# A change to a kernel

A Trainium2 kernel in raw Bass. Each change is traced through the code before it is run; then its result is given, and at the end why.

## The inputs

From the reference program:

~~~python
D_MODEL = 1024
BATCH = 1
SEQ = 512
DEPTH = 2
DEC_BATCH = 8
DEC_SEQ = 1
PAST_LEN = 4096
PAGE_SIZE = 128
N_EVEN = (DEPTH + 1) // 2
N_ODD = DEPTH // 2
EPS = 1e-6
A_HEADS = 4
A_WIDTH = D_MODEL // 2
A_DK = A_WIDTH // A_HEADS
A_DV = A_DK
A_CONV = 4
A_CHUNK = 64
B_HEAD = 64
B_WIDTH = D_MODEL // 2
B_HEADS = B_WIDTH // B_HEAD
B_LORA_W = 64
B_LORA_A = 64
B_LORA_G = 128
B_SHIFT_WIDTH = 3 * B_WIDTH + B_LORA_W + B_LORA_A + B_LORA_G
B_LN_EPS = 64e-5
EVEN_PROJ = 4 * A_WIDTH + 2 * A_HEADS + B_SHIFT_WIDTH
C_DK = 128
C_DV = 128
C_HEADS = D_MODEL // C_DK
C_WIDTH = C_HEADS * C_DK
C_CHUNK = 32
P_HEADS = 8
P_NKEYS = 128
P_NEXPERTS = P_NKEYS * P_NKEYS
P_DKEY = 256
P_TOPK = 16
P_BLOCK = 64
kernel_name = 'hybrid_mlstm_rwkv7_hgrn2_peer_step'
~~~

The reference program's inputs, by name, type and shape:

~~~text
x_prompt: float32 [1, 512, 1024]
x_sample: float32 [8, 1, 1024]
c_prompt: float32 [1, 1024]
c_sample: float32 [8, 1024]
state_mlstm_C: float32 [1, 8, 4, 128, 128]
state_mlstm_n: float32 [1, 8, 4, 128]
state_mlstm_m: float32 [1, 8, 4]
state_mlstm_conv: float32 [1, 8, 3, 1024]
state_rwkv_S: float32 [1, 8, 8, 64, 64]
state_rwkv_shift: float32 [1, 8, 1, 1792]
state_hgrn_S: float32 [1, 8, 8, 128, 128]
norm_mix_g: float32 [2, 1024]
norm_ffn_g: float32 [2, 1024]
norm_final_g: float32 [1024]
ada_w: float32 [2, 1024, 6144]
ada_b: float32 [2, 6144]
even_w_in: float32 [1, 1024, 3848]
even_w_out: float32 [1, 1024, 1024]
mlstm_conv_w: float32 [1, 4, 1024]
mlstm_conv_b: float32 [1, 1024]
mlstm_gate_b: float32 [1, 8]
mlstm_norm_g: float32 [1, 512]
rwkv_mu: float32 [1, 1792]
rwkv_w0: float32 [1, 512]
rwkv_w2: float32 [1, 64, 512]
rwkv_a0: float32 [1, 512]
rwkv_a2: float32 [1, 64, 512]
rwkv_g2: float32 [1, 128, 512]
rwkv_k_k: float32 [1, 512]
rwkv_k_a: float32 [1, 512]
rwkv_r_k: float32 [1, 512]
rwkv_ln_g: float32 [1, 512]
rwkv_ln_b: float32 [1, 512]
odd_w_in: float32 [1, 1024, 4096]
odd_w_out: float32 [1, 1024, 1024]
hgrn_lb_logits: float32 [1, 1024]
hgrn_norm_g: float32 [1, 128]
peer_w_q: float32 [2, 1024, 2048]
peer_keys: float32 [2, 8, 2, 128, 128]
peer_u: float32 [2, 16384, 1024]
peer_v: float32 [2, 16384, 1024]
~~~

## The kernel

This version passes the check below. Parts that the changes do not touch are left out, as marked.

~~~python
from contextlib import ExitStack
import numpy as np
import concourse.bass as bass
from concourse import mybir
from concourse.alu_op_type import AluOpType as ALU
ACT = mybir.ActivationFunctionType
AX = mybir.AxisListType.X
F32 = mybir.dt.float32
F32R = mybir.dt.float32r
U32 = mybir.dt.uint32
P = 128
D = 1024
DT = D // P
T = 512
TT = T // P
B = 8
N = T + B
HALF = (0, 256, N)
NB = 9
LAYERS = 2
EPS = 1e-6
AH, AW = 4, 512
BH, BD, BW = 8, 64, 512
CH = 8
PBT = 14
LN_EPS = 64e-5
NK, NH, TOPK = 128, 8, 16
RING = 3
# ... lines 29 to 31 left out
        self.sem = s.ctx.enter_context(s.nc.semaphore(name))
        self.base = 0
    def at(self, n):
        return self.base + n
    def close(self, n):
        self.base += n
class Chain(Signal):
    def link(self, eng, ins):
        self.base += 1
        ins.then_inc(self.sem, 1)
        eng.wait_ge(self.sem, self.base)
# ... lines 43 to 50 left out
        for i, (at, size) in enumerate(self.free):
# ... lines 52 to 63 left out
        for at, n in self.free:
# ... lines 65 to 72 left out
    def take(self, *shapes):
        taken = [self.arena.take(shape) for shape in shapes]
        self.places += taken
        return taken[0][0] if len(taken) == 1 else [ap for ap, _ in taken]
# ... lines 77 to 85 left out
def tiles_stage(s, groups, banks=1, blocks=(), kt=DT, ahead=None, begin=None, loaded=0):
    nc = s.nc
    slots = 8 // banks
    place = []
    count = {"act": 0, "dve": 0}
    for _, _, who, _ in groups:
# ... lines 92 to 94 left out
    through = [max([i + 1 for i, g in enumerate(groups) if g[0] == b]) for b in range(len(blocks))]
# ... lines 96 to 101 left out
            def _(pool):
                begin.pool(pool)
        @block.sync
        def _(sp):
            if begin is not None:
                begin.sp(sp)
            for b in range(loaded, len(blocks)):
                if b >= RING:
                    sp.wait_ge(s.filled.sem, s.filled.at(through[b - RING]))
                load_block(s, sp, b, blocks[b])
            if ahead is not None:
                ahead(sp)
# ... lines 114 to 128 left out
        def _(act):
            if begin is not None:
                begin.act(act)
            for i, (_, _, who, drain) in enumerate(groups):
                if who == "act":
                    act.wait_ge(s.filled.sem, s.filled.at(i + 1))
                    drain(nc.scalar, slot(i)).then_inc(s.act_drained.sem, 1)
        @block.vector
        def _(dve):
            if begin is not None:
                begin.dve(dve)
            for i, (_, _, who, drain) in enumerate(groups):
                if who == "dve":
                    dve.wait_ge(s.filled.sem, s.filled.at(i + 1))
                    drain(nc.vector, slot(i)).then_inc(s.dve_drained.sem, 1)
# ... lines 144 to 148 left out
def copy(eng, nc, out, in_):
    return nc.scalar.copy(out, in_) if eng is nc.scalar else nc.vector.tensor_copy(out, in_)
# ... lines 151 to 174 left out
        for src, at in pieces:
# ... lines 176 to 179 left out
def other(i):
    return "dve" if i % 2 == 0 else "act"
ROWS = {}
# ... lines 183 to 192 left out
        at = 0
# ... lines 194 to 199 left out
def load_rows(s, mods):
    nc, io = s.nc, s.io
    rows, xtok = s.rows, s.xtok
    def put(name, src, at=0):
        tile, first, _ = ROWS[name]
# ... lines 205 to 220 left out
    first = [(xtok[:, i, :], io["x_prompt"][0, i * P:(i + 1) * P, :]) for i in range(TT)]
# ... lines 222 to 233 left out
        def keep(out, pattern, base, mult, op, in_=o, fill=0.0):
# ... lines 235 to 259 left out
    begin.dve, begin.pool, begin.sp, begin.act, begin.pe = dve_first, masks, load_x, load_rest, x_there
    groups = []
    for k in range(DT):
        groups.append(transposes(s, [(xtok[:, i, k * P:(k + 1) * P], i * P) for i in range(TT)], "dve",
                                 lambda eng, ps, k=k: copy(eng, nc, s.x[:, k, 0:T], ps[:, 0:T])))
# ... lines 265 to 276 left out
    tiles_stage(s, groups, begin=begin)
# ... lines 278 to 280 left out
def col(s, name, i=0, n=1):
    tile, first, _ = ROWS[name]
    return s.cols[:, tile, first + i:first + i + n]
# ... lines 284 to 287 left out
        self.s, self.layer, self.first, self.count = s, layer, first, last - first
        self.ring, self.rows, self.slots = ring, rows, ring.shape[1]
        self.made = [pair[0] for pair in banks]
        self.turned = [pair[1] for pair in banks]
# ... lines 292 to 317 left out
        if self.turned[i] in self.turned[:i]:
# ... lines 319 to 345 left out
    def close(self):
        s = self.s
        for sem in (s.mod_made, s.mod_kept, s.mod_turned, s.mod_done):
            sem.close(self.count)
        for slot in range(self.slots):
            s.mod_loaded[slot].close(16 * len(range(slot, self.count, self.slots)))
def mix_norm(s, layer, blocks, mods=None):
    nc = s.nc
    ps, x, h = s.ps, s.x, s.h
    s.mod = s.mods[layer]
    gain, shift, scale = col(s, "mix_g", layer * DT, DT), mod_part(s, 0), mod_part(s, 1)
    parts = (slice(0, HALF[1]), slice(HALF[1], N))
    widths = (HALF[1], N - HALF[1])
    units = range(mods.count) if mods else ()
    with nc.Block() as block:
        @block.sync
        def _(sp):
            for i in range(FRONT_MODS, mods.count if mods else 0):
                mods.load(sp, i)
            load_blocks(s, sp, blocks[0:RING])
        @block.scalar
        def _(act):
            a = nc.scalar
            if mods:
                a.activation(s.sc[:], col(s, "c", 0, 72).rearrange("p (b k) -> p k b", k=DT), ACT.Silu).then_inc(
                    s.c_ready.sem, 1)
            for k in range(DT):
                a.activation(h[:, k, :], x[:, k, :], ACT.Square).then_inc(s.sq_ready.sem, 1)
            act.wait_ge(s.sum_ready.sem, s.sum_ready.at(1))
            act.wait_ge(s.root_ready.sem, s.root_ready.at(1))
            for j in range(2):
                ins = a.activation(s.rstd[:, parts[j]], ps[:, j, 0:widths[j]], ACT.Sqrt, bias=s.small[:, 0:1], scale=1.0 / D)
            ins.then_inc(s.root_ready.sem, 1)
            if mods:
                mods.on_act(act, units)
            act.wait_ge(s.gain_ready.sem, s.gain_ready.at(1))
            for k in range(0, DT, 2):
                act.wait_ge(s.xn_ready.sem, s.xn_ready.at(k + 1))
                a.activation(h[:, k, 0:T], h[:, k, 0:T], ACT.Identity, bias=shift[:, k, 0:1], scale=s.modA[:, k, 0:1])
        @block.tensor
# ... lines 386 to 395 stand in the diff
        @block.vector
        def _(dve):
# ... lines 398 to 403 stand in the diff
                v.tensor_tensor(h[:, k, :], x[:, k, :], s.rstd[:], ALU.mult).then_inc(s.xn_ready.sem, 1)
            if mods:
                dve.wait_ge(s.mod_done.sem, s.mod_done.at(mods.count))
            v.scalar_tensor_tensor(s.modA[:], scale, 1.0, gain.unsqueeze(2).to_broadcast([P, DT, NB]),
                                   ALU.add, ALU.mult).then_inc(s.gain_ready.sem, 1)
            dve.wait_ge(s.gain_ready.sem, s.gain_ready.at(1))
            dve.wait_ge(s.xn_ready.sem, s.xn_ready.at(DT))
            for k in range(1, DT, 2):
                v.tensor_scalar(h[:, k, 0:T], h[:, k, 0:T], s.modA[:, k, 0:1], shift[:, k, 0:1], ALU.mult, ALU.add)
            link(v.tensor_tensor(h[:, :, T:N], h[:, :, T:N], s.modA[:, :, 1:NB], ALU.mult))
            v.tensor_tensor(h[:, :, T:N], h[:, :, T:N], shift[:, :, 1:NB], ALU.add)
# ... lines 415 to 466 stand in the diff
    edges = [0, 512, 1024, 1536, 2048, 2056] + [2056 + 512 * i for i in range(1, 4)] + [3848]
    return [s.io["even_w_in"][0][:, a:z] for a, z in zip(edges[:-1], edges[1:])]
def even_projection(s, e):
    nc = s.nc
    blocks = even_blocks(s)
    groups = []
    def qk_drain(k):
        def drain(eng, ps):
# ... lines 475 to 478 left out
    def pb_drain(k):
        def drain(eng, ps):
# ... lines 481 to 483 left out
    def o_drain(k):
        def drain(eng, ps):
# ... lines 486 to 488 left out
    for k in range(8):
        groups.append(feature_tile(s, k // 4, (k % 4) * P, P, s.h, other(k), qk_drain(k)))
    for t in range(TT + 1):
        n = P if t < TT else B
        groups.append(token_tile(s, 2, t, s.h, 0, 512, other(t),
                                 lambda eng, ps, t=t, n=n: copy(eng, nc, e.v[0:n, t, :], ps[0:n, 0, :])))
    for k in range(4):
        groups.append(feature_tile(s, 3, k * P, P, s.h, "act", o_drain(k)))
    for g in range(2):
        groups.append(feature_tile(s, 4, 4 * g, 4, s.h, "dve", to_columns(s, e.gates[:, g, :])))
    for k in range(PBT):
        groups.append(feature_tile(s, 5 + k // 4, (k % 4) * P, P, s.h, other(k), pb_drain(k)))
# ... lines 501 to 505 left out
    begin.sp = begin.act = begin.pe = lambda engine: None
    tiles_stage(s, groups, banks=2, blocks=blocks, ahead=lambda sp: [e.mods.load(sp, i) for i in range(3)],
                loaded=RING, begin=begin)
    s.zeroed.close(1)
MIX_MODS = 12
def even_mix(s, e):
    nc = s.nc
    with nc.Block() as block:
        @block.vector
        def _(dve):
# ... lines 516 to 537 left out
            shift = col(s, "shift_s", 0, 112).rearrange("p (b k) -> p k b", k=PBT)
# ... lines 539 to 549 left out
        def _(sp):
            for i in range(3, MIX_MODS + 3):
                e.mods.load(sp, i)
        @block.tensor
        def _(pe):
            e.mods.on_pe(pe, range(MIX_MODS))
        @block.scalar
        def _(act):
            e.mods.on_act(act, range(5))
            for k in range(8):
                act.wait_ge(s.step_dve.sem, s.step_dve.at(k + 1))
                nc.scalar.activation(e.qkc[:, k, :], e.qkc[:, k, :], ACT.Silu).then_inc(s.step_act.sem, 1)
            e.mods.on_act(act, range(5, MIX_MODS))
# ... lines 563 to 570 left out
        def _(act):
            act.wait_ge(s.step_dve.sem, s.step_dve.at(1))
            nc.scalar.activation(rw[:, 0, :], rw[:, 0, :], ACT.Exp, scale=-1.0).then_inc(s.step_act.sem, 1)
            act.wait_ge(s.step_act.sem, s.step_act.at(1))
            nc.scalar.activation(rw[:, 0, :], rw[:, 0, :], ACT.Ln, bias=1.0).then_inc(s.step_act.sem, 1)
            e.mods.on_act(act, range(MIX_MODS, e.mods.count))
        @block.tensor
        def _(pe):
            e.mods.on_pe(pe, range(MIX_MODS, e.mods.count))
# ... lines 580 to 608 left out
        def _(sp):
            for i in range(MIX_MODS + 3, e.mods.count):
                e.mods.load(sp, i)
            sp.wait_ge(s.dve_chain.sem, s.dve_chain.base)
            with nc.allow_non_contiguous_dma("a few stabilisers"):
                sp.dma_start(s.out[4].rearrange("o b h -> h (o b)"), e.m_out[:, 0:1]).then_inc(s.stored.sem, 16)
                sp.dma_start(s.out[11].rearrange("o b h -> h (o b)"), e.m_out[:, 1:1 + B]).then_inc(s.stored.sem, 16)
# ... lines 616 to 621 left out
    ps, rw = s.ps, e.rw
    heads = lambda ap: ap.rearrange("p (h t) -> p h t", h=AH)
    at = lambda h: slice(h * P, (h + 1) * P)
# ... lines 625 to 777 left out
        def _(sp):
            sp.wait_ge(s.ml_carried.sem, s.ml_carried.at(TT))
            sp.dma_start(s.out[2].rearrange("o b h k v -> k (o b h) v"), e.C[:, TT - 1]).then_inc(s.stored.sem, 16)
            sp.wait_ge(s.stored.sem, s.stored.at(16))
    s.stored.close(16)
    for sem in (s.ml_rows, s.ml_counted):
        sem.close(1)
    s.ml_asked.close(TT - 1)
    for sem in (s.ml_sums, s.ml_masked, s.ml_scored, s.ml_exped, s.ml_keyed, s.ml_outer, s.ml_carried, s.ml_read,
                s.ml_inverse, s.ml_spread, s.ml_kept, s.ml_done):
# ... lines 788 to 790 left out
    ps = s.ps
    with nc.Block() as block:
        @block.sync
        def _(sp):
            for b in range(B):
                sp.dma_start(e.Cs[:, b * AH:(b + 1) * AH, :],
                             s.io["state_mlstm_C"][0, b].rearrange("h k v -> k h v")).then_inc(s.loaded.sem, 16)
            sp.wait_ge(s.step_dve.sem, s.step_dve.at(B + 1))
            for b in range(B):
                sp.dma_start(s.out[9][0, b].rearrange("h k v -> k h v"), e.Cs[:, b * AH:(b + 1) * AH, :]).then_inc(s.stored.sem, 16)
            sp.wait_ge(s.stored.sem, s.stored.at(16 * B))
        @block.gpsimd
        def _(pool):
            block_masks(s, pool, e.bd, (16, 32, 64))
# ... lines 805 to 824 left out
        def _(act):
            act.wait_ge(s.step_pe.sem, s.step_pe.at(1))
            nc.scalar.activation(e.sv[:, 0:3, :], ps[:, 0, 0:3 * AH * B].rearrange("p (a b) -> p a b", a=3),
                                 ACT.Exp).then_inc(s.step_act.sem, 1)
# ... lines 829 to 866 left out
def head_norm(s, buf, heads, gains, gate, sq, pick, blocks=()):
    nc = s.nc
    ps = s.ps
    half = lambda j: slice(HALF[j], HALF[j + 1])
# ... lines 871 to 874 left out
        def _(sp):
            load_blocks(s, sp, blocks)
# ... lines 877 to 932 left out
def residual_projection(s, weight, part, kt=DT):
# ... lines 934 to 944 left out
    groups = [feature_tile(s, k // 4, (k % 4) * P, P, s.h, "dve", drain_of(k), kt) for k in range(DT)]
    tiles_stage(s, groups, banks=2, blocks=blocks, loaded=2)
    with nc.Block() as block:
        @block.vector
        def _(dve):
            nc.vector.tensor_tensor(s.x[:, :, T:N], s.x[:, :, T:N], s.tmp8[:], ALU.add)
def block_masks(s, pool, bd, sizes):
    nc = s.nc
    link = lambda ins: s.pool_chain.link(pool, ins)
    for i, n in enumerate(sizes):
        o = bd[:, i, :].rearrange("p (a b) -> p a b", b=n)
        ones = s.ones[:].rearrange("p (a b) -> p a b", b=n)
        link(nc.gpsimd.affine_select(out=o, in_=ones, pattern=[[-n, P // n], [0, n]], base=0,
                                     channel_multiplier=1, compare_op=ALU.is_ge, fill=0.0))
        ins = nc.gpsimd.affine_select(out=o, in_=o, pattern=[[n, P // n], [0, n]], base=n - 1,
                                      channel_multiplier=-1, compare_op=ALU.is_ge, fill=0.0)
# ... lines 961 to 963 left out
    link = lambda ins: s.dve_chain.link(dve, ins)
# ... lines 965 to 972 left out
    for i, (big, small) in enumerate(((b32, b16), (b64, b32))):
# ... lines 974 to 990 left out
    io = s.io
    xb = e.xb
    ps = s.ps
    r, kb, vb = xb[:, 0:4, :], xb[:, 4:8, :], xb[:, 8:12, :]
    half = lambda j: slice(HALF[j], HALF[j + 1])
# ... lines 996 to 1001 left out
        for i, (_, _, n, dst) in enumerate(e.stores):
# ... lines 1003 to 1020 left out
    begin.sp, begin.act, begin.pe, begin.dve, begin.pool = loads, curves, lora_there, squares, cleared
# ... lines 1022 to 1035 left out
    tiles_stage(s, [lora(k, which) for k, which in (
        (0, 1), (0, 2), (1, 1), (1, 2), (2, 1), (2, 2), (3, 1), (3, 2), (0, 0), (1, 0), (2, 0), (3, 0))], banks=2, begin=begin)
# ... lines 1038 to 1074 left out
        def _(act):
            for j in range(2):
                act.wait_ge(s.step_dve.sem, s.step_dve.at(1 + j))
                nc.scalar.activation(roots[:, half(j)], roots[:, half(j)], ACT.Sqrt).then_inc(s.step_act.sem, 1)
# ... lines 1079 to 1114 left out
    ps, xb = s.ps, e.xb
# ... lines 1116 to 1134 left out
        def _(act):
            nc.scalar.activation(e.ldx[:, :, T:N], e.ld[:, :, T:N], ACT.Exp).then_inc(s.step_act.sem, 1)
            for b in range(B):
                act.dma_start(e.S[64:P, b], state(b, 1)).then_inc(s.state_loaded[b].sem, 16)
        @block.gpsimd
        def _(pool):
            for i in range(5):
                nc.gpsimd.memset(e.rows[:, i, :], 0.0).then_inc(s.zeroed.sem, 1)
# ... lines 1143 to 1200 left out
        def _(sp):
            for i in range(2, e.mods.count):
                e.mods.load(sp, i)
        @block.tensor
        def _(pe):
            e.mods.on_pe(pe, range(e.mods.count))
# ... lines 1207 to 1229 left out
        def _(act):
            act.wait_ge(s.step_dve.sem, s.step_dve.at(1))
            nc.scalar.activation(e.t1[:, :, 0:T], e.cum[:], ACT.Exp).then_inc(s.step_act.sem, 1)
            nc.scalar.activation(e.t2[:, :, 0:T], e.cum[:], ACT.Exp, scale=-1.0).then_inc(s.step_act.sem, 1)
            nc.scalar.activation(e.ld[:, :, 0:T], e.ld[:, :, 0:T], ACT.Exp).then_inc(s.step_act.sem, 1)
            e.mods.on_act(act, range(e.mods.count))
# ... lines 1236 to 1241 left out
    ps, xb = s.ps, e.xb
    chunk_rows = (slice(0, 64), slice(64, P))
    heads = [(i % 2, 64 * (i // 2)) for i in range(4)]
    def place(x, blk):
        return slice(2 * x, 2 * x + 2), slice(blk * P, (blk + 1) * P), slice(2 * blk, 2 * blk + 2)
    def parts(x):
        own = State()
        half = lambda buf: buf[:, x]
# ... lines 1250 to 1255 left out
        mm, b = nc.tensor.matmul, 4 * x
# ... lines 1257 to 1493 left out
        first, second = stream(engine, 0), stream(engine, 1)
# ... lines 1495 to 1499 left out
        def _(pe):
            alternate(products, pe)
        @block.vector
        def _(dve):
            alternate(sums, dve)
        @block.scalar
        def _(act):
            alternate(copies, act)
# ... lines 1508 to 1513 left out
    ps, xb = s.ps, e.xb
# ... lines 1515 to 1552 left out
        def _(sp):
            for i in range(3):
                e.mods.load(sp, i)
            sp.wait_ge(s.step_dve.sem, s.step_dve.at(10))
            sp.dma_start(s.out[6][0, 0].rearrange("h v k -> v h k"), e.Zout[:]).then_inc(s.stored.sem, 16)
            sp.wait_ge(s.stored.sem, s.stored.at(16))
# ... lines 1559 to 1561 left out
def rwkv_output(s, e):
    nc = s.nc
    ps = s.ps
    half = lambda j: slice(HALF[j], HALF[j + 1])
    wide = lambda j: HALF[j + 1] - HALF[j]
    roots, bank = s.rs2[0:BH, 0, :], lambda k: (6, 4)[k % 2]
    with nc.Block() as block:
        @block.sync
        def _(sp):
            for i in range(3, e.mods.count):
                e.mods.load(sp, i)
            load_blocks(s, sp, column_blocks(s.io["even_w_out"][0]))
# ... lines 1574 to 1601 left out
        def _(act):
# ... lines 1603 to 1607 left out
            for j in range(2):
                nc.scalar.activation(roots[:, half(j)], ps[0:BH, 4 + j, 0:wide(j)], ACT.Sqrt, bias=s.small[0:BH, 1:2],
                                     scale=1.0 / BD).then_inc(s.step_act.sem, 1)
# ... lines 1611 to 1642 left out
def rwkv(s, e):
    four = [P, 4, N]
# ... lines 1645 to 1652 left out
    e.S, e.rows, e.sprod, e.sa = e.take([P, B, 4, 64], [P, 5, 512], [P, 4, 64], [P, 4])
# ... lines 1654 to 1660 left out
    half = [P, 2, 4, 64]
# ... lines 1662 to 1679 left out
GJ = 8
# ... lines 1681 to 1687 left out
def turn_u(s, q, dve, n):
# ... lines 1689 to 1694 left out
    s.nc.vector.transpose(q.uT[:, n % 2].rearrange("p k (b e) -> p k b e", b=4),
                          q.u[:, slot, :, n % TJ, :].rearrange("p b (k i) -> p k b i", i=32)).then_inc(q.turned.sem, 1)
def high_u(s, q, act, n):
    act.wait_ge(q.turned.sem, q.turned.at(n + 1))
    if n >= 3:
        act.wait_ge(q.hidden_sum.sem, q.hidden_sum.at(n - 2))
    s.nc.scalar.copy(q.uTs[:, n % 3, 0], q.uT[:, n % 2]).then_inc(q.u_high.sem, 1)
# ... lines 1702 to 1712 left out
def peer_start(s, q, layer):
    nc = s.nc
    ps, x, h = s.ps, s.x, s.h
    w = s.io["peer_w_q"][layer]
    gain, shift, scale = col(s, "ffn_g", layer * DT, DT), mod_part(s, 3), mod_part(s, 4)
    left, right = slice(0, HALF[1]), slice(HALF[1], N)
    widths = (HALF[1], N - HALF[1])
    bank = lambda k: 2 * (k % 2)
    with nc.Block() as block:
        @block.sync
        def _(sp):
# ... lines 1724 to 1729 left out
            for head in range(NH):
                sp.dma_start(q.keys[:, 2 * head:2 * head + 2, :],
# ... lines 1732 to 1738 stand in the diff
                                 h[32 * r:32 * r + 32, 2 * quarter:2 * quarter + 2, 0:T]).then_inc(q.h_turned.sem, 16)
            sp.wait_ge(q.hrow_kept.sem, q.hrow_kept.at(1))
# ... lines 1741 to 1756 left out
        def _(pe):
            mm = nc.tensor.matmul
            def scores(k):
# ... lines 1760 to 1774 left out
                    pe.wait_ge(q.hrow_kept.sem, q.hrow_kept.at(1))
                ins = mm(ps[0:B, 6 + group % 2, (k % 4) * P:(k % 4 + 1) * P], q.qT[:, k % 2, T:N], q.keysT[:, k, :],
# ... lines 1777 to 1794 stand in the diff
                    pe.wait_ge(q.wq_loaded[b % WQ].sem, q.wq_loaded[b % WQ].at(16 * (b // WQ + 1)))
                if k >= 2:
# ... lines 1797 to 1802 stand in the diff
                ins.then_inc(q.asked.sem, 1)
                if k == 0:
                    pe.wait_ge(q.keys_kept.sem, q.keys_kept.at(4))
                    for d in range(DT):
                        ins = nc.tensor.transpose(ps[0:B, 6 + d // 4, (d % 4) * P:(d % 4 + 1) * P], h[:, d, T:N],
                                                  s.ident[:])
# ... lines 1809 to 1812 left out
        @block.scalar
        def _(act):
# ... lines 1815 to 1829 stand in the diff
                    halves = ps[:, 4, :].rearrange("p (a t k) -> p a t k", a=2, t=2)
                    a.copy(q.scores[:, :, k, :], halves[:, 0])
                    if k >= 4:
                        act.wait_ge(q.sc_stored[k % 4].sem, q.sc_stored[k % 4].at(16 * (k // 4)))
                    a.copy(q.sc[:, k % 4], halves[:, 1]).then_inc(q.sc_act.sem, 1)
                if k % 4 == 3:
# ... lines 1836 to 1839 left out
                    a.copy(q.ssc[:, group % 2], ps[0:B, 6 + group % 2, :]).then_inc(q.ss_kept.sem, 1)
            for k in range(HC):
                act.wait_ge(q.asked.sem, q.asked.at(k + 1))
                a.copy(q.qT[:, k % 2, left], ps[:, bank(k), 0:widths[0]]).then_inc(q.q_act.sem, 1)
                if k:
                    keep(k - 1)
                if 4 <= k < 8:
                    if k == 4:
                        act.wait_ge(q.h_turned.sem, q.h_turned.at(16 * 16))
                    for d in (2 * k - 8, 2 * k - 7):
                        a.copy(q.hs[:, 0, d, :], q.hp[:, d, :]).then_inc(q.hs_high.sem, 1)
# ... lines 1851 to 1854 left out
        def _(dve):
            v = nc.vector
            link = lambda ins: s.dve_chain.link(dve, ins)
# ... lines 1858 to 1868 stand in the diff
                dve.wait_ge(q.keys_made.sem, q.keys_made.at(g + 1))
                v.tensor_copy(q.keysT[:, 4 * g:4 * g + 4, :],
# ... lines 1871 to 1878 left out
            for k in range(HC):
                dve.wait_ge(q.asked.sem, q.asked.at(k + 1))
                v.tensor_copy(q.qT[:, k % 2, right], ps[:, bank(k) + 1, 0:widths[1]]).then_inc(q.q_dve.sem, 1)
# ... lines 1882 to 1895 left out
            keep(HC - 1)
        @block.gpsimd
# ... lines 1898 to 1904 stand in the diff
        sem.close(n)
    for i in range(WQ):
        q.wq_loaded[i].close(16 * HC // 2 // WQ)
def top16_rows(s, dve, vals, idx, src, work, rows):
    v = s.nc.vector
    link = lambda ins: s.dve_chain.link(dve, ins)
# ... lines 1911 to 1934 left out
def peer_hidden(s, q, layer):
    nc = s.nc
    ps = s.ps
# ... lines 1938 to 1949 left out
    def routing(dve):
        v = nc.vector
        link = lambda ins: s.dve_chain.link(dve, ins)
# ... lines 1953 to 1967 left out
        def sample_routing():
            n = B * NH
            dve.wait_ge(q.sc_loaded[0].sem, q.sc_loaded[0].at(32))
            top, topi, topf, gate = q.top[0:n, 0:2], q.topi[0:n, 0:2], q.topf[0:n, 0:2], q.gate[0:n, 0:1]
# ... lines 1972 to 1999 left out
        def sample_sums():
            n = B * NH
            gate = q.gate[0:n, 0:1]
# ... lines 2003 to 2044 left out
        for t in range(TT):
# ... lines 2046 to 2054 left out
            four = [P, NH, TOPK, TOPK]
# ... lines 2056 to 2100 left out
        sums = sample_sums()
# ... lines 2102 to 2118 left out
        group, part = k // 4, (k // 4) % 2
# ... lines 2120 to 2319 left out
    for sem, n in ((q.turned, NK), (q.u_high, NK), (q.u_ready, NK), (q.hidden_sum, NK), (q.gelu_ready, NK),
                   (q.onehot, QUADS), (q.weighed, QUADS), (q.gates_made, QUADS), (q.gates_copied, QUADS), (q.picks, TT), (q.picks_turned, TT),
                   (q.chosen, TT), (q.shifted, TT + 1), (q.exped, TT + 1), (q.routed, TT + 1), (q.s_picked, 1), (q.s_stored, 32),
                   (q.s_turned, 32), (q.s_dotted, B), (q.s_gelu, 1), (q.s_weighted, 1), (q.s_summed, B), (q.s_flat, 1),
                   (q.s_columns, 1)):
# ... lines 2325 to 2338 left out
def load_gates(s, q, sp, group):
    part = group % 2
    sp.dma_start(q.g[:, part], s.gate_dram[group]).then_inc(q.g_loaded[part].sem, 16)
# ... lines 2342 to 2347 left out
def high_v(s, q, act, n):
# ... lines 2349 to 2351 left out
    if n >= 3:
        act.wait_ge(q.out_sum.sem, q.out_sum.at(n - 2))
    s.nc.scalar.copy(q.vs[n % 3][:, 0], q.v[slot][:, n % TJ, :]).then_inc(q.v_high.sem, 1)
# ... lines 2355 to 2359 left out
def gate_rows(s, q, dve, n):
    part = (n // GJ) % 2
    dve.wait_ge(q.hid_loaded[n % 4].sem, q.hid_loaded[n % 4].at(16 * (n // 4 + 1)))
    if n % GJ == 0:
        dve.wait_ge(q.g_loaded[part].sem, q.g_loaded[part].at(16 * (n // (2 * GJ) + 1)))
    if n >= 2:
        dve.wait_ge(q.w_ready.sem, q.w_ready.at(n - 1))
    s.nc.vector.tensor_tensor(q.w[n % 2], q.hid_in[:, n % 4], q.g[:, part, :, n % GJ], ALU.mult).then_inc(q.gated.sem, 1)
def high_w(s, q, act, n):
    act.wait_ge(q.gated.sem, q.gated.at(n + 1))
    s.nc.scalar.copy(q.ws[n % 3][:, 0], q.w[n % 2]).then_inc(q.w_high.sem, 1)
# ... lines 2371 to 2374 left out
def peer_outputs(s, q, layer):
    nc = s.nc
    ps = s.ps
    f32 = lambda ap: ap.bitcast(F32)
    with nc.Block() as block:
# ... lines 2380 to 2393 left out
        def _(act):
            for n in range(1, NK):
                high_v(s, q, act, n)
                high_w(s, q, act, n)
        @block.gpsimd
        def _(pool):
            for n in range(1, NK):
                low_v(s, q, pool, n)
        @block.vector
        def _(dve):
# ... lines 2404 to 2414 stand in the diff
                pe.wait_ge(q.v_ready.sem, q.v_ready.at(n + 1))
                pe.wait_ge(q.w_ready.sem, q.w_ready.at(n + 1))
                for o in range(DT):
                    for vp, wp in ((0, 0), (0, 1), (1, 0)):
                        ins = nc.tensor.matmul(ps[:, o, :], q.vs[n % 3][:, vp, o * P:(o + 1) * P], q.ws[n % 3][:, wp],
                                               start=n == 0 and (vp, wp) == (0, 0), stop=n == NK - 1 and vp == 1)
                ins.then_inc(q.out_sum.sem, 1)
    for sem in (q.v_high, q.v_ready, q.gated, q.w_high, q.w_ready, q.out_sum):
        sem.close(NK)
# ... lines 2424 to 2486 left out
LEVELS = (64, 32, 16, 8, 4, 2, 1)
def odd_projection(s, o):
    nc = s.nc
    w = s.io["odd_w_in"][0]
    groups = []
# ... lines 2492 to 2500 left out
    for half in range(2):
        for t in range(TT + 1):
            n = P if t < TT else B
            groups.append(token_tile(s, 4 + half, t, s.h, 0, 512, "dve",
                                     lambda eng, ps, t=t, n=n, half=half: copy(
# ... lines 2506 to 2516 left out
    begin.sp = begin.act = begin.pe = lambda engine: None
    tiles_stage(s, groups, banks=2, blocks=column_blocks(w), begin=begin, loaded=RING,
                ahead=lambda sp: [o.mods.load(sp, i) for i in range(2)])
# ... lines 2520 to 2527 left out
        def _(sp):
            for i in range(2, 10):
                o.mods.load(sp, i)
                if i >= 6:
                    for b in (2 * i - 12, 2 * i - 11):
                        sp.dma_start(o.S8[:, b], s.io["state_hgrn_S"][0, b].rearrange("h k v -> k h v")).then_inc(
                            s.state_loaded[b].sem, 16)
        @block.tensor
        def _(pe):
            o.mods.on_pe(pe, range(8))
        @block.scalar
        def _(act):
            nc.scalar.activation(o.k[:], o.k[:], ACT.Sigmoid).then_inc(s.step_act.sem, 1)
            act.wait_ge(s.step_dve.sem, s.step_dve.at(1))
            nc.scalar.activation(lbw[:, 0, :], lbw[:, 0, :], ACT.Exp).then_inc(s.step_act.sem, 1)
            o.mods.on_act(act, range(3))
            act.wait_ge(s.step_dve.sem, s.step_dve.at(2))
            nc.scalar.activation(o.b[:], o.b[:], ACT.Ln).then_inc(s.step_act.sem, 1)
            o.mods.on_act(act, range(3, 8))
# ... lines 2547 to 2572 left out
    ps = s.ps
# ... lines 2574 to 2576 left out
        def _(sp):
            for i in (10, 11):
                o.mods.load(sp, i)
            for b in range(B):
                sp.wait_ge(s.step_dve.sem, s.step_dve.at(2 * b + 3))
                sp.dma_start(s.out[15][0, b].rearrange("h k v -> k h v"), o.S8[:, b]).then_inc(s.stored.sem, 16)
            sp.wait_ge(s.stored.sem, s.stored.at(16 * B))
# ... lines 2584 to 2613 left out
        def _(act):
            o.mods.on_act(act, range(8, 12))
            act.wait_ge(s.step_pe.sem, s.step_pe.at(B + 1))
            for j in range(2):
                ins = nc.scalar.copy(o.so[:, wide(j)], ps[0:B, 4 + j, :])
            ins.then_inc(s.step_act.sem, 1)
# ... lines 2620 to 2643 left out
def hgrn_masks(s, o, dve):
    v = s.nc.vector
    link = lambda ins: s.dve_chain.link(dve, ins)
    dve.wait_ge(s.block_made.sem, s.block_made.at(len(LEVELS) - 1))
    for i in range(len(LEVELS)):
        big = s.ones[:] if i == 0 else o.bd[:, i - 1, :]
        small = s.ident[:] if i == len(LEVELS) - 1 else o.bd[:, i, :]
# ... lines 2651 to 2655 left out
def hgrn_prompt(s, o):
    nc = s.nc
    ps = s.ps
# ... lines 2659 to 2661 left out
    four = lambda ap: ap.rearrange("p (h t) -> p h t", h=4)
    part = lambda buf, u: buf[:, 4 * units[u][1]:4 * units[u][1] + 4, units[u][0] * P:(units[u][0] + 1) * P]
# ... lines 2664 to 2666 left out
    with nc.Block() as block:
# ... lines 2668 to 2734 left out
        def _(pe):
            mm = nc.tensor.matmul
            at = lambda h, a=0, z=P: slice(h * P + a, h * P + z)
            for u in range(len(units)):
# ... lines 2739 to 2745 left out
                for j in range(SCORES):
# ... lines 2747 to 2750 left out
                    if i < NL:
                        pe.wait_ge(o.scaled.sem, o.scaled.at(SUBS * u + 2 + i))
# ... lines 2753 to 2776 left out
                ins.then_inc(o.summed.sem, 1)
        @block.sync
        def _(sp):
            sp.wait_ge(o.carried.sem, o.carried.at(len(units)))
            sp.dma_start(s.out[8][0, 0].rearrange("h k v -> k h v"), o.S[:]).then_inc(s.stored.sem, 16)
            sp.wait_ge(s.stored.sem, s.stored.at(16))
    s.stored.close(16)
def odd_layer(s, o):
    s.wring = s.bufs.take([P, RING, DT, 512])
    mix_norm(s, 1, column_blocks(s.io["odd_w_in"][0]))
    o.apart, o.decayed, o.scaled, o.scored = s.ml_spread, s.ml_exped, s.ml_inverse, s.ml_scored
    o.masked, o.turned, o.keyed, o.valued = s.ml_masked, s.ml_read, s.ml_keyed, s.ml_outer
    o.summed, o.carried, o.drained = s.ml_sums, s.ml_carried, s.ml_done
# ... lines 2790 to 2792 left out
    wmod, rows = o.take([P, 2, DT, MU], [NB, 2, MU])
# ... lines 2794 to 2805 left out
    o.A, o.S = o.take([P, 2, 4, P], [P, CH, P])
# ... lines 2807 to 2810 left out
    head_norm(s, s.h, CH, lambda k: col(s, "hnorm", 0), o.g, o.sq, o.pick, column_blocks(s.io["odd_w_out"][0]))
    o.give()
    residual_projection(s, s.io["odd_w_out"][0], 2)
# ... lines 2814 to 2837 stand in the diff
    v = s.nc.vector
    with s.nc.Block() as block:
        @block.vector
        def _(dve):
            h = e.hist
            v.tensor_copy(h[:, 0:24].rearrange("p (j k) -> p k j", j=3), e.qk[:, :, T:T + 3])
            for j in range(3):
                v.tensor_copy(h[:, 24:216].rearrange("p (b j k) -> p j k b", b=B, j=3)[:, j], e.qk_s[:, :, :, j + 1])
            v.tensor_copy(h[:, 216:230], e.pb[:, :, T])
            v.tensor_copy(h[:, 230:342].rearrange("p (b k) -> p k b", b=B), e.pb[:, :, 1 + T:1 + N])
def even_layer(s, e):
# ... lines 2849 to 2860 left out
    four = [P, TT, AH, P]
# ... lines 2862 to 2874 left out
    rows = lambda i: s.out[i].rearrange("o b j (k p) -> (o b j k) p", p=P)
# ... lines 2876 to 2879 left out
    tiles_stage(s, [transposes(s, [(src[:, a:a + n], 0)], "dve",
                               lambda eng, ps, i=i, n=n: s.nc.vector.tensor_copy(e.rows_out[0:n, i, :], ps[0:n, 0:P]))
# ... lines 2882 to 2886 left out
def build(nc, io, out):
    with ExitStack() as ctx:
        s = State()
        s.nc, s.ctx, s.io, s.out = nc, ctx, io, out
# ... lines 2891 to 2893 left out
        s.filled = Signal(s, "filled")
        s.act_drained = Signal(s, "act_drained")
        s.dve_drained = Signal(s, "dve_drained")
        s.consts = Signal(s, "consts")
        s.loaded = Signal(s, "loaded")
        s.x_loaded = Signal(s, "x_loaded")
        s.stored = Signal(s, "stored")
        s.sq_ready = Signal(s, "sq_ready")
        s.sum_ready = Signal(s, "sum_ready")
        s.root_ready = Signal(s, "root_ready")
        s.state_loaded = [Signal(s, f"state_loaded{b}") for b in range(B)]
        s.rows_made = Signal(s, "rows_made")
        s.rows_kept = Signal(s, "rows_kept")
# ... lines 2907 to 2910 left out
        s.xn_ready = Signal(s, "xn_ready")
        s.gain_ready = Signal(s, "gain_ready")
# ... lines 2913 to 2917 left out
        s.ml_sums = Signal(s, "ml_sums")
# ... lines 2919 to 2926 left out
        s.ml_spread = Signal(s, "ml_spread")
        s.ml_done = Signal(s, "ml_done")
# ... lines 2929 to 2934 stand in the diff
        s.weights = [Signal(s, f"weights{r}") for r in range(RING)]
        s.dve_chain, s.act_chain, s.pool_chain = Chain(s, "dve_chain"), Chain(s, "act_chain"), Chain(s, "pool_chain")
# ... lines 2937 to 2939 left out
        s.mods = [sb(f"mod{layer}", [P, 48, NB]) for layer in range(LAYERS)]
        s.modA, s.sc = sb("modA", [P, DT, NB]), sb("sc", [P, DT, NB])
        s.rstd, s.small = sb("rstd", [P, N]), sb("small", [P, 8])
# ... lines 2943 to 2960 left out
        first = Mods(s, 0, 0, 8, wmod, rows, bank_pairs(2, 3, 4, 5, 8))
# ... lines 2962 to 3050 left out
def kernel(**inputs):
# ... lines 3052 to 3056 left out
    arrays, io = {}, {}
    for name in _INS:
        a = _np.ascontiguousarray(inputs[name])
        arrays[f"in_{name}_dram"] = a
        io[name] = nc.dram_tensor(f"in_{name}_dram", a.shape, _mybir.dt.from_np(a.dtype), kind="ExternalInput").ap()
# ... lines 3062 to 3065 left out
~~~

## The check

Each version is built for the chip and then run in the instruction-level simulator with its race detector on. The run must end, and the outputs must be finite and agree with the reference within bounds. A version can fail by a data race, a semaphore race, a deadlock, NaN or inf, wrong values, a read of memory that it has not written, or a refusal by the build. The simulator fills memory that was never written with NaN and refuses most reads of bytes that still belong to an earlier tile. The race detector takes semaphore waits and drains, with what follows from them, as order. Queue order serves between TensorE's matmuls and transposes, except in the row-tile case below; on another engine it does not order a compute instruction's write after an earlier compute instruction's read, whatever the distance. It also counts as data races, when nothing orders them, two engines on one PSUM bank and 32-partition quadrant, reads included; two matmuls from different row tiles of one tiling mode into one bank and quadrant; and two Pool instructions in which different Q7 cores both read or both write the same 16 partitions, the cores being counted from each operand's start partition. A wait on an engine's compute instruction covers its earlier compute instructions. Most reads of SBUF or PSUM bytes last written under another tensor's name are refused, padding included.

## Change 1, to the kernel above

~~~diff
--- before.py
+++ after.py
@@ -386,10 +386,10 @@
         def _(pe):
             if mods:
                 pe.wait_ge(s.c_ready.sem, s.c_ready.at(1))
-            for k in range(DT):
-                pe.wait_ge(s.sq_ready.sem, s.sq_ready.at(k + 1))
+            for k in range(0, DT, 2):
+                pe.wait_ge(s.sq_paired.sem, s.sq_paired.at(k // 2 + 1))
                 for j in range(2):
-                    ins = nc.tensor.matmul(ps[:, j, 0:widths[j]], s.ones[:], h[:, k, parts[j]], start=k == 0, stop=k == DT - 1)
+                    ins = nc.tensor.matmul(ps[:, j, 0:widths[j]], s.ones[:], h[:, k, parts[j]], start=k == 0, stop=k == DT - 2)
             ins.then_inc(s.sum_ready.sem, 1)
             if mods:
                 mods.on_pe(pe, units)
@@ -398,6 +398,9 @@
             v = nc.vector
             link = lambda ins: s.dve_chain.link(dve, ins)
             v.memset(s.small[:, 0:1], EPS).then_inc(s.root_ready.sem, 1)
+            for k in range(0, DT, 2):
+                dve.wait_ge(s.sq_ready.sem, s.sq_ready.at(k + 2))
+                v.tensor_tensor(h[:, k, :], h[:, k, :], h[:, k + 1, :], ALU.add).then_inc(s.sq_paired.sem, 1)
             dve.wait_ge(s.root_ready.sem, s.root_ready.at(2))
             link(v.reciprocal(s.rstd[:], s.rstd[:]))
             for k in range(DT):
@@ -415,52 +418,8 @@
     if mods:
         mods.close()
         s.c_ready.close(1)
-    for sem, n in ((s.sq_ready, DT), (s.sum_ready, 1), (s.root_ready, 2), (s.xn_ready, DT), (s.gain_ready, 1)):
+    for sem, n in ((s.sq_ready, DT), (s.sq_paired, DT // 2), (s.sum_ready, 1), (s.root_ready, 2), (s.xn_ready, DT), (s.gain_ready, 1)):
         sem.close(n)
-def modulated_norm(s, gain, shift, scale):
-    nc = s.nc
-    x, h = s.x, s.h
-    n_sq, n_sum, n_root = s.sq_ready, s.sum_ready, s.root_ready
-    with nc.Block() as block:
-        @block.scalar
-        def _(act):
-            for k in range(DT):
-                nc.scalar.activation(h[:, k, :], x[:, k, :], ACT.Square).then_inc(n_sq.sem, 1)
-            act.wait_ge(n_sum.sem, n_sum.at(1))
-            act.wait_ge(n_root.sem, n_root.at(1))
-            nc.scalar.activation(s.rstd[:, 0:256], s.ps[:, 0, 0:256], ACT.Sqrt, bias=s.small[:, 0:1], scale=1.0 / D)
-            nc.scalar.activation(s.rstd[:, 256:N], s.ps[:, 1, 0:N - 256], ACT.Sqrt, bias=s.small[:, 0:1],
-                                 scale=1.0 / D).then_inc(n_root.sem, 1)
-        @block.tensor
-        def _(pe):
-            for k in range(DT):
-                pe.wait_ge(n_sq.sem, n_sq.at(k + 1))
-                for j in range(2):
-                    ins = nc.tensor.matmul(s.ps[:, j, 0:HALF[j + 1] - HALF[j]], s.ones[:], h[:, k, HALF[j]:HALF[j + 1]],
-                                           start=k == 0, stop=k == DT - 1)
-            ins.then_inc(n_sum.sem, 1)
-        @block.vector
-        def _(dve):
-            v = nc.vector
-            link = lambda ins: s.dve_chain.link(dve, ins)
-            v.memset(s.small[:, 0:1], EPS).then_inc(n_root.sem, 1)
-            if scale is not None:
-                link(v.scalar_tensor_tensor(s.modA[:], scale, 1.0, gain.unsqueeze(2).to_broadcast([P, DT, NB]),
-                                            ALU.add, ALU.mult))
-            dve.wait_ge(n_root.sem, n_root.at(2))
-            link(v.reciprocal(s.rstd[:], s.rstd[:]))
-            link(v.tensor_tensor(h[:], x[:], s.rstd[:].unsqueeze(1).to_broadcast([P, DT, N]), ALU.mult))
-            for k in range(DT):
-                if scale is None:
-                    v.tensor_scalar(h[:, k, :], h[:, k, :], gain[:, k:k + 1], None, ALU.mult)
-                else:
-                    v.tensor_scalar(h[:, k, 0:T], h[:, k, 0:T], s.modA[:, k, 0:1], shift[:, k, 0:1], ALU.mult, ALU.add)
-            if scale is not None:
-                link(v.tensor_tensor(h[:, :, T:N], h[:, :, T:N], s.modA[:, :, 1:NB], ALU.mult))
-                link(v.tensor_tensor(h[:, :, T:N], h[:, :, T:N], shift[:, :, 1:NB], ALU.add))
-    n_sq.close(DT)
-    n_sum.close(1)
-    n_root.close(2)
 def mod_part(s, i):
     return s.mod[:, i * DT:(i + 1) * DT, :]
 def even_blocks(s):
@@ -1732,7 +1691,7 @@
                              s.io["peer_keys"][layer, head].rearrange("c k d -> k c d")).then_inc(q.keys_loaded.sem, 16)
             for b in range(1, WQ):
                 load_w(b)
-            sp.wait_ge(q.h_made.sem, q.h_made.at(DT))
+            sp.wait_ge(q.h_made.sem, q.h_made.at(2 * DT))
             for quarter in range(4):
                 for r in range(4):
                     sp.dma_start(q.hp[32 * quarter:32 * quarter + 32].rearrange("p (c r) t -> p r c t", r=4)[:, r],
@@ -1777,18 +1736,17 @@
                          start=True, stop=True)
                 if k % 4 == 3:
                     ins.then_inc(q.ss_made.sem, 1)
-            for k in range(DT):
-                pe.wait_ge(s.sq_ready.sem, s.sq_ready.at(k + 1))
+            for k in range(0, DT, 2):
+                pe.wait_ge(s.sq_paired.sem, s.sq_paired.at(k // 2 + 1))
                 for j, part in enumerate((left, right)):
-                    ins = mm(ps[:, j, 0:widths[j]], s.ones[:], h[:, k, part], start=k == 0, stop=k == DT - 1)
-            ins.then_inc(s.sum_ready.sem, 1)
+                    ins = mm(ps[:, j, 0:widths[j]], s.ones[:], h[:, k, part], start=k == 0, stop=k == DT - 2)
+                    if k == DT - 2:
+                        ins.then_inc(s.sum_ready.sem, 1)
             pe.wait_ge(q.keys_loaded.sem, q.keys_loaded.at(16 * NH))
             for g in range(4):
                 for i in range(4):
                     ins = nc.tensor.transpose(ps[:, 4 + g, i * P:(i + 1) * P], q.keys[:, 4 * g + i, :], s.ident[:])
                 ins.then_inc(q.keys_made.sem, 1)
-            pe.wait_ge(q.h_made.sem, q.h_made.at(DT))
-            pe.wait_ge(q.h_side.sem, q.h_side.at(1))
             for k in range(HC):
                 b = k // 2
                 if k % 2 == 0:
@@ -1797,6 +1755,10 @@
                     pe.wait_ge(q.q_act.sem, q.q_act.at(k - 1))
                     pe.wait_ge(q.q_dve.sem, q.q_dve.at(k - 1))
                 for j, part in enumerate((left, right)):
+                    if k == 0:
+                        pe.wait_ge(q.h_made.sem, q.h_made.at(DT * (j + 1)))
+                        if j == 1:
+                            pe.wait_ge(q.h_side.sem, q.h_side.at(1))
                     for d in range(DT):
                         ins = mm(ps[:, bank(k) + j, 0:widths[j]], q.wq[b % WQ][:, d, (k % 2) * P:(k % 2 + 1) * P],
                                  h[:, d, part], start=d == 0, stop=d == DT - 1)
@@ -1815,15 +1777,16 @@
             a = nc.scalar
             for k in range(DT):
                 a.activation(h[:, k, :], x[:, k, :], ACT.Square).then_inc(s.sq_ready.sem, 1)
-            act.wait_ge(s.sum_ready.sem, s.sum_ready.at(1))
             act.wait_ge(s.root_ready.sem, s.root_ready.at(1))
-            a.activation(s.rstd[:, left], ps[:, 0, 0:widths[0]], ACT.Sqrt, bias=s.small[:, 0:1], scale=1.0 / D)
-            a.activation(s.rstd[:, right], ps[:, 1, 0:widths[1]], ACT.Sqrt, bias=s.small[:, 0:1],
-                         scale=1.0 / D).then_inc(s.root_ready.sem, 1)
-            for k in range(DT):
-                act.wait_ge(q.xn.sem, q.xn.at(k + 1))
-                a.activation(h[:, k, 0:T], h[:, k, 0:T], ACT.Identity, bias=shift[:, k, 0:1],
-                             scale=s.modA[:, k, 0:1]).then_inc(q.h_made.sem, 1)
+            for j, part in enumerate((left, right)):
+                act.wait_ge(s.sum_ready.sem, s.sum_ready.at(1 + j))
+                a.activation(s.rstd[:, part], ps[:, j, 0:widths[j]], ACT.Sqrt, bias=s.small[:, 0:1],
+                             scale=1.0 / D).then_inc(s.root_ready.sem, 1)
+            for j in range(2):
+                for k in range(DT):
+                    act.wait_ge(q.xn.sem, q.xn.at(2 * j + k // 4 + 1))
+                    a.activation(h[:, k, 256 * j:256 * j + 256], h[:, k, 256 * j:256 * j + 256], ACT.Identity,
+                                 bias=shift[:, k, 0:1], scale=s.modA[:, k, 0:1]).then_inc(q.h_made.sem, 1)
             def keep(k):
                 if k % 2 == 0:
                     act.wait_ge(q.sc_made.sem, q.sc_made.at(k + 1))
@@ -1858,11 +1821,16 @@
             v.memset(s.small[:, 0:1], EPS).then_inc(s.root_ready.sem, 1)
             link(v.scalar_tensor_tensor(s.modA[:], scale, 1.0, gain.unsqueeze(2).to_broadcast([P, DT, NB]),
                                         ALU.add, ALU.mult))
-            dve.wait_ge(s.root_ready.sem, s.root_ready.at(2))
-            link(v.reciprocal(s.rstd[:], s.rstd[:]))
-            for k in range(DT):
-                v.tensor_tensor(h[:, k, :], x[:, k, :], s.rstd[:], ALU.mult).then_inc(q.xn.sem, 1)
-            dve.wait_ge(q.xn.sem, q.xn.at(DT))
+            for k in range(0, DT, 2):
+                dve.wait_ge(s.sq_ready.sem, s.sq_ready.at(k + 2))
+                v.tensor_tensor(h[:, k, :], h[:, k, :], h[:, k + 1, :], ALU.add).then_inc(s.sq_paired.sem, 1)
+            for j, part in enumerate((left, right)):
+                dve.wait_ge(s.root_ready.sem, s.root_ready.at(2 + j))
+                link(v.reciprocal(s.rstd[:, part], s.rstd[:, part]))
+                four = s.rstd[:, part].unsqueeze(1).to_broadcast([P, 4, widths[j]])
+                for k in (0, 4):
+                    v.tensor_tensor(h[:, k:k + 4, part], x[:, k:k + 4, part], four, ALU.mult).then_inc(q.xn.sem, 1)
+            dve.wait_ge(q.xn.sem, q.xn.at(4))
             link(v.tensor_tensor(h[:, :, T:N], h[:, :, T:N], s.modA[:, :, 1:NB], ALU.mult))
             v.tensor_tensor(h[:, :, T:N], h[:, :, T:N], shift[:, :, 1:NB], ALU.add).then_inc(q.h_side.sem, 1)
             for g in range(4):
@@ -1898,7 +1866,7 @@
         def _(pool):
             for n in range(2):
                 low_u(s, q, pool, n)
-    for sem, n in ((s.sq_ready, DT), (s.sum_ready, 1), (s.root_ready, 2), (q.xn, DT), (q.h_made, DT), (q.h_side, 1),
+    for sem, n in ((s.sq_ready, DT), (s.sq_paired, DT // 2), (s.sum_ready, 2), (s.root_ready, 3), (q.xn, 4), (q.h_made, 2 * DT), (q.h_side, 1),
                    (q.h_turned, 16 * 16), (q.hs_high, DT), (q.hs_low, DT), (q.keys_loaded, 16 * NH), (q.keys_made, 4),
                    (q.keys_kept, 4), (q.asked, HC), (q.q_act, HC), (q.q_dve, HC), (q.sc_made, HC), (q.sc_act, HC // 2),
                    (q.sc_dve, HC // 2), (q.ss_made, 4), (q.ss_kept, 4), (q.hrow_made, 1), (q.hrow_kept, 1)):
@@ -2404,11 +2372,12 @@
             for n in range(1, NK):
                 gate_rows(s, q, dve, n)
                 low_w(s, q, dve, n)
-            gate = mod_part(s, 5)
-            dve.wait_ge(q.out_sum.sem, q.out_sum.at(NK))
-            for k in range(DT):
-                nc.vector.scalar_tensor_tensor(s.x[:, k, 0:T], ps[:, k, :], gate[:, k, 0:1], s.x[:, k, 0:T],
-                                               ALU.mult, ALU.add)
+            if layer < LAYERS - 1:
+                gate = mod_part(s, 5)
+                dve.wait_ge(q.out_sum.sem, q.out_sum.at(NK))
+                for k in range(DT):
+                    nc.vector.scalar_tensor_tensor(s.x[:, k, 0:T], ps[:, k, :], gate[:, k, 0:1], s.x[:, k, 0:T],
+                                                   ALU.mult, ALU.add)
         @block.tensor
         def _(pe):
             for n in range(NK):
@@ -2814,24 +2783,86 @@
     s.bufs.give(s.wring)
 def final_output(s, f):
     nc = s.nc
-    modulated_norm(s, col(s, "final_g", 0, DT), None, None)
-    f.y = f.take([P, TT + 1, D])
-    groups = []
-    for t in range(TT + 1):
-        n = P if t < TT else B
-        for g in range(2):
-            groups.append((
-                None, lambda ps, w, t=t, n=n, g=g: [nc.tensor.transpose(
-                    ps[0:n, i * P:(i + 1) * P], s.h[:, 4 * g + i, t * P:t * P + n], s.ident[:]) for i in range(4)][-1],
-                 other(g), lambda eng, ps, t=t, n=n, g=g: copy(eng, nc, f.y[0:n, t, g * 512:(g + 1) * 512], ps[0:n, :])))
-    tiles_stage(s, groups)
+    ps, x = s.ps, s.x
+    f.y, f.squares, f.gain = f.take([P, TT + 1, D], [P, 2 * TT + 2, 512], [P, D])
+    f.sums, f.scale = f.take([P, TT + 1, 2], [P, TT + 1])
+    updated, turned, squared, rooted, scaled = s.xn_ready, s.filled, s.sq_ready, s.root_ready, s.act_drained
+    summed = s.sum_ready
+    gate = mod_part(s, 5)
+    rows = lambda t: P if t < TT else B
+    place = lambda t: (t, 4 + t) if t < TT else (0, 4)
+    def root(act, t):
+        act.wait_ge(summed.sem, summed.at(t + 1))
+        part = f.scale[0:rows(t), t:t + 1]
+        nc.scalar.activation(part, part, ACT.Sqrt).then_inc(rooted.sem, 1)
     with nc.Block() as block:
         @block.sync
         def _(sp):
+            sp.dma_start(f.gain[:], s.io["norm_final_g"].rearrange("(o d) -> o d", o=1).to_broadcast([P, D])).then_inc(
+                s.loaded.sem, 16)
             for t in range(TT):
+                sp.wait_ge(scaled.sem, scaled.at(t + 1))
                 sp.dma_start(s.out[0][0, t * P:(t + 1) * P, :], f.y[:, t, :]).then_inc(s.stored.sem, 16)
+            sp.wait_ge(scaled.sem, scaled.at(TT + 1))
             sp.dma_start(s.out[1].rearrange("b t d -> (b t) d"), f.y[0:B, TT, :]).then_inc(s.stored.sem, 16)
             sp.wait_ge(s.stored.sem, s.stored.at(16 * (TT + 1)))
+        @block.tensor
+        def _(pe):
+            for half in range(2):
+                pe.wait_ge(updated.sem, updated.at(4 * half + 4))
+                for t in range(TT):
+                    for i in range(4):
+                        k = 4 * half + i
+                        ins = nc.tensor.transpose(ps[:, place(t)[half], i * P:(i + 1) * P], x[:, k, t * P:(t + 1) * P], s.ident[:])
+                    ins.then_inc(turned.sem, 1)
+            pe.wait_ge(scaled.sem, scaled.at(1))
+            for half in range(2):
+                for i in range(4):
+                    ins = nc.tensor.transpose(ps[0:B, place(TT)[half], i * P:(i + 1) * P], x[:, 4 * half + i, T:N], s.ident[:])
+                ins.then_inc(turned.sem, 1)
+        @block.scalar
+        def _(act):
+            for half in range(2):
+                for t in range(TT):
+                    act.wait_ge(turned.sem, turned.at(TT * half + t + 1))
+                    nc.scalar.activation(f.squares[:, TT * half + t, :], ps[:, place(t)[half], :], ACT.Square,
+                                         accum_out=f.sums[:, t, half:half + 1]).then_inc(squared.sem, 1)
+                    if half and t:
+                        root(act, t - 1)
+            root(act, TT - 1)
+            act.wait_ge(turned.sem, turned.at(2 * TT + 2))
+            for half in range(2):
+                nc.scalar.activation(f.squares[0:B, 2 * TT + half, :], ps[0:B, place(TT)[half], :], ACT.Square,
+                                     accum_out=f.sums[0:B, TT, half:half + 1]).then_inc(squared.sem, 1)
+            root(act, TT)
+        @block.vector
+        def _(dve):
+            v = nc.vector
+            link = lambda ins: s.dve_chain.link(dve, ins)
+            for k in range(DT):
+                v.scalar_tensor_tensor(x[:, k, 0:T], ps[:, k, :], gate[:, k, 0:1], x[:, k, 0:T],
+                                       ALU.mult, ALU.add).then_inc(updated.sem, 1)
+            dve.wait_ge(s.loaded.sem, s.loaded.at(16))
+            for t in range(TT + 1):
+                n = rows(t)
+                first, second = place(t)
+                dve.wait_ge(squared.sem, squared.at(TT + t + 1 if t < TT else 2 * TT + 2))
+                link(v.tensor_tensor(f.scale[0:n, t:t + 1], f.sums[0:n, t, 0:1], f.sums[0:n, t, 1:2], ALU.add))
+                v.tensor_scalar(f.scale[0:n, t:t + 1], f.scale[0:n, t:t + 1], 1.0 / D, EPS, ALU.mult, ALU.add).then_inc(summed.sem, 1)
+                dve.wait_ge(rooted.sem, rooted.at(t + 1))
+                link(v.reciprocal(f.scale[0:n, t:t + 1], f.scale[0:n, t:t + 1]))
+                for half in range(2):
+                    part = slice(512 * half, 512 * half + 512)
+                    ins = v.scalar_tensor_tensor(f.y[0:n, t, part], ps[0:n, place(t)[half], :], f.scale[0:n, t:t + 1], f.gain[0:n, part],
+                                                 ALU.mult, ALU.mult)
+                ins.then_inc(scaled.sem, 1)
+    s.loaded.close(16)
+    updated.close(DT)
+    turned.close(2 * TT + 2)
+    squared.close(2 * TT + 2)
+    scaled.close(TT + 1)
+    summed.close(TT + 1)
+    rooted.close(TT + 1)
     s.stored.close(16 * (TT + 1))
     f.give()
 def even_tails(s, e):
@@ -2929,6 +2960,7 @@
         s.block_made, s.zeroed = Signal(s, "block_made"), Signal(s, "zeroed")
         s.step_pe = Signal(s, "step_pe")
         s.ml_rows, s.ml_kept = s.root_ready, s.sq_ready
+        s.sq_paired = s.ml_sums
         s.ml_counted, s.ml_asked = s.sum_ready, s.xn_ready
         s.step_act = Signal(s, "step_act")
         s.step_dve = Signal(s, "step_dve")
~~~

### Trace

1. Hunks, in diff order:
   - `mix_norm` PE: matmuls over even k, waiting on `sq_paired`, into PSUM banks 0 and 1.
   - `mix_norm` DVE: four in-place pair sums into even `h[:, k, :]`.
   - Closes gain `sq_paired`; `modulated_norm` is removed.
   - `peer_start` SP: waits for `h_made` 16.
   - `peer_start` PE: paired sums, `sum_ready` raised twice, `h_made`/`h_side` waits moved inside k == 0.
   - `peer_start` ACT and DVE: root, reciprocal and normalisation by column halves; `xn` counts 4, `root_ready` 3.
   - `peer_outputs`: the x update is skipped on the last layer.
   - `final_output`: rewritten, over all eight banks, with `f.squares`, `f.gain`, `f.sums`, `f.scale`.
   - `build`: `s.sq_paired = s.ml_sums`.

2. `mix_norm` pair sums. ACT raises `sq_ready` 1 to 8. DVE waits for 2, 4, 6, 8 and writes h0, h2, h4, h6, raising `sq_paired` 1 to 4. PE waits at k = 0, 2, 4, 6 for `k // 2 + 1` = 1, 2, 3, 4; start is at 0 and stop at 6 = DT - 2. All eight squares enter the sum.

3. Does DVE later overwrite `h[:, k, :]` while a reader remains? The write of x times rstd follows `root_ready.at(2)`, raised by ACT after `sum_ready`, raised by the last matmul, which follows `sq_paired` 4. The pair sums' own reads of odd h, and PE's reads, are therefore both ordered before it. DVE queue order is not needed. `root_ready` 1 comes from the memset and 2 from ACT, which itself waited for 1.

4. Is the alias safe? `ml_sums` is made above the `sq_paired` line in `build`, and both names hold one object, so `close(DT // 2)` moves the shared base. The even mixer and the odd layer (`o.summed = s.ml_sums`) use it in other Blocks. No overlap inside `mix_norm` or `peer_start` is printed.

5. `peer_start`, sums and roots. At k = 6 the j = 0 matmul raises `sum_ready` to 1 and the j = 1 matmul to 2. ACT waits for 1, reads bank 0 and raises `root_ready` to 2; then waits for 2, reads bank 1 and raises it to 3. While ACT reads bank 0, PE can only be writing bank 1 or the transposes in banks 4 to 7. No bank conflict arises here.

6. The left half is normalised while the right sum may still run. Does that destroy squares? `left` is columns 0:256, `right` is 256:520. After `root_ready` 2 DVE writes only `h[:, k:k + 4, left]`; a j = 1 matmul in flight reads only the right columns. Writes of the right columns follow `root_ready` 3, hence `sum_ready` 2. DVE's pair-sum reads are ordered through `sq_paired` 4, since the j = 0 matmul at k = 6 waited on it. The reciprocal of `rstd[:, left]` and ACT's Sqrt into the right part are disjoint; each reciprocal is linked before its reader.

7. Counts of `xn`: j = 0 gives 1 (k 0 to 3) and 2 (k 4 to 7); j = 1 gives 3 and 4. ACT waits `2 * j + k // 4 + 1`: j = 0, k = 0 gives 1; j = 0, k = 7 gives 2; j = 1, k = 7 gives 4. `modA` is linked before any `xn`. ACT writes 0:256 then 256:512, never T:N, while DVE modifies T:N after its wait for `xn` 4. `h_made` reaches 16, and the closes 2, 3, 4, 16 agree.

8. The moved PE waits: at k = 0, j = 0 PE waits for `h_made` 8 and writes bank 0, whose ACT read precedes that increment. At j = 1 it waits for 16 and `h_side` 1 before bank 1 and columns 256:520. The transposes of `h[:, d, T:N]` come after both. SP's copy of all 512 columns waits for 16. DVE reaches `h_side` without any wait on PE beyond `sum_ready` through ACT, so no cycle exists.

9. `peer_outputs`, last layer: nobody waits for `out_sum` 128 in that Block. Does `final_output` read unfinished PSUM? The next reader is in a later Block; `mix_norm` ends with an unsignalled DVE write of h that later Blocks read, so Block ends order engines. What uses PSUM between the two functions is in left-out lines; the sample semaphores close in `peer_hidden`, and nothing printed writes PSUM in between. `mod_part(s, 5)` still selects layer 1, set by `mix_norm`.

10. `final_output`, DVE to PE: DVE reads bank k and raises `updated` k + 1. PE waits for 4 and writes banks 0 to 3 while DVE may read 4 to 7; then for 8, and writes 4 to 7. Every x element transposed is updated first, and T:N is not touched here.

11. ACT counts: `turned` 1 to 4 for half 0, 5 to 8 for half 1; `squared` follows. DVE at t waits for `squared` 5 + t, by which time ACT has read banks t and 4 + t. ACT proceeds to bank 5 + t while DVE reads t and 4 + t: distinct banks. `root(0)` runs after the t = 1 square; DVE needs only `squared` 5 to raise `summed` 1, so no deadlock. At t = 3 `root(3)` follows the loop, with `summed` 4 coming from `squared` 8.

12. Sample tile: PE waits for `scaled` 1, raised by the second DVE read at t = 0 and covering the first; ACT's reads of banks 0 and 4 precede it through `squared` 5. `turned` becomes 10, ACT raises `squared` 9 and 10, DVE waits for 10, `rooted` and `scaled` reach 5. The closes 8, 10, 10, 5, 5, 5, 80 agree.

13. Memory: y 20 KiB, squares 20 KiB, gain 4 KiB, with peer buffers expected back in the arena. `f.sums` is fully written by `accum_out` on the rows read; gain arrives before `loaded` 16; `f.scale` steps are linked or signalled. Each DVE instruction has one PSUM tensor input at most, which the Trainium skill's PSUM page allows. The input key `norm_final_g` cannot be checked on the printed lines.

14. Forecast: a pass. The riskiest new access is the final stage's DVE read of banks left by the previous Block, closed by the Block boundary; next is the half-column overwrite of h, closed by `root_ready.at(2 + j)`. What remains is the unseen code between the two functions.

Verdict before the run: it passes the check (chance of passing: 83 in 100).

### Result

The version failed with a data race.

~~~text
RaceCondition: Single-core race (core 0)
WRITE(h) without proper synchronization with prior op READ(h) which is PE instruction #11767, but this WRITE is only synchronized with PE instructions through #11766.
Prior Instruction I-24054 :  PE Matmult wait:S[ml_sums]>=17 out=[dt.float32@ps_set:[[4096, 128], [1, 256]]] in=[dt.float32@h_set:[[4160, 128], [1, 256]], dt.float32@ones_set:[[128, 128], [1, 128]]] start_tensor_calc=True stop_tensor_calc=False tile_size=(128, 128) tile_position=(0, 0) 
Current Instruction I-24518 : ACT Activation out=[dt.float32@h_set:[[4160, 128], [1, 520]]] in=[dt.float32@x_set:[[4160, 128], [1, 520]], 0, 1, 0] func=ActivationFunctionType.Square  update:S[sq_ready]++1
~~~

## Trying a fix

ACT's Square write of `h` follows a PE read that should come after it. The PE matmul starts its group, reads 256 columns and waits for `ml_sums` 17, so the base is 16. In `peer_start` that wait is for the first pair sum. It passed early, although `sq_paired` had not been raised there. `hgrn_prompt` raises `o.summed`, which is `s.ml_sums`, once per unit, but closes only `s.stored`. Nothing reused it before `s.sq_paired = s.ml_sums`. In layer 1's `peer_start` the count is therefore above the base by `len(units)`. Step 4 took the shared object for safety, but only `close` moves the base. A repair that keeps the alias must account for these increments. Closing `o.summed` does so where they arise and keeps the alias; no other printed reuse has this gap.

~~~diff
--- before.py
+++ after.py
@@ -2751,4 +2751,5 @@
             sp.wait_ge(s.stored.sem, s.stored.at(16))
     s.stored.close(16)
+    o.summed.close(len(units))
 def odd_layer(s, o):
     s.wring = s.bufs.take([P, RING, DT, 512])
~~~

The base then equals the semaphore's value when layer 1 enters `peer_start`, so the first PE wait needs a real pair sum, which itself follows the squares. The new count rests on the one printed raise at the end of the unit loop; a further raise in a left-out line would make it wrong, which is unlikely. The larger risk is `final_output`, which had not yet been reached: unseen PSUM use before it, or the input key. Chance of passing: 78 in 100.

The patched version passed the check.

The pass confirms that closing `o.summed` restores the count that PE's first wait needs, and that one raise per unit was the whole total. The patched version was not run on a chip. The patch cures the fault: it changes the numbers waited for, adds no instruction or wait, and gives up no part of the change. Giving `s.sq_paired` a `Signal` of its own would be another place to mend; no run tried it.

## Why change 1 failed

The rule, from the code's `Signal`: `at(n)` names the nth new increment only if every earlier increment was closed. In the passing kernel PE waited on `sq_ready`, and no printed line waits on `ml_sums` after the odd layer. A chip would be harmed too (not run): the Trainium skill says engines synchronise only through semaphores, so PE can sum stale `h`.

The trace in hindsight. Step 4 went wrong. It noted that "both names hold one object" and that `o.summed = s.ml_sums`, then asked only whether uses overlap inside a Block. It assumed that every earlier user closes exactly what it increments. A running total of increments against closes through the two layers would have exposed the gap before the second `peer_start`.

Step 2 counts the waits of `mix_norm`, where the base is clean, and holds; no step repeated that count for `peer_start` in layer 1. Step 6 then rested on `sq_paired` for the order of the pair sums' reads before the overwrites in `peer_start`; in the second layer that route is missing until the patched version, though DVE's wait in `link` on the reciprocal also covers those reads. Step 14 put the remaining risk between the last two functions, away from the fault. The other counts in steps 7, 8, 11 and 12 stand.

To carry over. When a change puts new waits on an existing semaphore, total every increment and every `close` under all its names up to each new wait, because an unclosed last use is harmless only until something waits on that semaphore again.
